# A change to a kernel

A Trainium2 kernel in Tile. Each change is traced through the code before it is run; then its result is given, and at the end why.

## The inputs

From the reference program:

~~~python
D_MODEL = 1024
BATCH = 1
SEQ = 512
DEPTH = 1
CHUNK = 64
MIX_WIDTH = D_MODEL
CONV_W = MIX_WIDTH // 2
LRU_W = MIX_WIDTH - CONV_W
N_CONV_HEADS = 8
N_LRU_HEADS = 8
CONV_HD = CONV_W // N_CONV_HEADS
LRU_HD = LRU_W // N_LRU_HEADS
SHORT_CONV_K = 3
LRU_CONV_K = 4
LRU_C = 8.0
N_IN = 3 * CONV_W + 2 * LRU_W
PEER_HEADS = 8
PEER_TOPK = 16
N_KEYS = 128
N_EXPERTS = N_KEYS * N_KEYS
PEER_DK = 128
PEER_DK_HALF = PEER_DK // 2
PEER_BLOCK = 128
EPS = 1e-6
Q_BLOCK = 128
A_HEADS = 8
A_HEAD_DIM = 64
A_WIDTH = A_HEADS * A_HEAD_DIM
B_HEADS = 8
B_Q_RANK = 256
B_KV_RANK = 128
B_NOPE = 64
B_ROPE = 32
B_V_DIM = 64
B_WIDTH = B_HEADS * B_V_DIM
ROPE_BASE = 10000.0
FFN_HIDDEN = 2816
NORM_EPS = 1e-6
NEG_INF = -1e30
IN_SIZES = (A_WIDTH, A_WIDTH, A_WIDTH, A_HEADS, B_Q_RANK, B_KV_RANK, B_ROPE, D_MODEL, D_MODEL)
IN_WIDTH = 3 * A_WIDTH + A_HEADS + B_Q_RANK + B_KV_RANK + B_ROPE + 2 * D_MODEL
_drawn_inputs = setup_inputs
def setup_inputs(seed=0):
    out = dict(first_inputs(seed))
    for name, value in second_inputs(seed + 1).items():
        if name != "x":
            out[name + "_2"] = value
    return out
def setup_inputs(seed=0):
    import zlib
    import numpy as np
    out = dict(_drawn_inputs(seed))
    spreads = {}
    factors = {'norm1_g': 4.772,
     'conv_b_b': 2.77,
     'b_r': 8.0,
     'b_i': 8.0,
     'gn_a': 8.0,
     'gn_b': 8.0,
     'norm2_g': 6.252,
     'norm_mix_g_2': 3.368,
     'q_a_norm_g_2': 8.0,
     'kv_a_norm_g_2': 8.0,
     'b_gate_2': 8.0,
     'norm_ffn_g_2': 6.956}
    for name, (base, spread) in spreads.items():
        noise = np.random.default_rng([zlib.crc32(name.encode()), seed]).standard_normal(out[name].shape)
        drawn = base * np.exp(spread * noise) if base else spread * noise
        out[name] = __import__('jax').numpy.asarray(drawn.astype(out[name].dtype))
    for name, factor in factors.items():
        out[name] = (out[name] * factor).astype(out[name].dtype)
    return out
~~~

## The kernel

This version passes the check below. Parts that the changes do not touch are left out, as marked.

~~~python
from contextlib import ExitStack
import numpy as np
import concourse.bass as bass
import concourse.tile as tile
from concourse import mybir
F32 = mybir.dt.float32
F32R = mybir.dt.float32r
F16 = mybir.dt.float16
I32 = mybir.dt.int32
U32 = mybir.dt.uint32
AF = mybir.ActivationFunctionType
ALU = mybir.AluOpType
AX = mybir.AxisListType
PSUM = bass.MemoryType.PSUM
DRAM = bass.MemoryType.DRAM
P = 128
T = 512
D = 1024
KT = D // P
TD = 384
RING = 22
SP = 66
U_EVERY = 3.5
G_EVERY = 4
W_ACT = 1.0
W_BOTH = 4.3
W_V = 1.9
LAST = 3
NE = 128
TB = 16
NTB = TD // TB
W_IN = (0, 1, 4, 5, 2, 3, 6, 7, 8, 9)
HEADS = {7: (0, 4, 5, 6, 7), 16: (1, 2), 19: (3,)}
GATE_A = (1, 4, 5, 7)
GATE_B = (1, 3, 5, 6)
EPS = 1e-6
NEG = -3.0e38
FF = 2816
FT = FF // P
ROWS = [16 // (a + 1) for a in range(16)]
STARTS = [sum(ROWS[:a]) for a in range(16)]
NCAND = sum(ROWS)
VECS = [("c", 8), ("b_ada", 48), ("norm1", 8), ("norm2", 8), ("final", 8), ("tap_a", 12), ("tap_b", 16),
# ... lines 44 to 46 left out
VOFF = {}
# ... lines 48 to 51 left out
NV = _o
class K:
    def __init__(self, tc, a, ctx):
        self.tc, self.nc, self.a, self.ctx = tc, tc.nc, a, ctx
    def pool(self, name, bufs=1, space=None, ctx=None, side=None):
        kw = {} if space is None else {"space": space}
        if side:
            kw["side"] = side
        if space is not DRAM:
            kw["reuse_waits"] = "tile"
        return (ctx or self.ctx).enter_context(self.tc.tile_pool(name=name, bufs=bufs, **kw))
    def v(self, name, i=0, n=1):
        o, w = VOFF[name]
        return self.vec[:, o + i:o + i + n]
    def after(self, ins, before):
        self.tc.add_manual_dep(ins.ins, before.ins.name, mybir.DependencyInfo(
            mybir.DependencyClass.NoSync, mybir.DependencyReason.SCHED_ONLY), reason="pace")
    def split(self, hi, lo, src, eng=None):
        self.nc.scalar.activation(hi, src, AF.Copy)
        (eng or self.nc.vector).tensor_tensor(lo, src, hi.bitcast(F32), op=ALU.subtract)
    def wload(self, src, cols):
        raw = self.rawp.tile([P, 2048], F32, name="raw")
        self.nc.sync.dma_start(raw[:, :cols], src)
        return raw
    def wsplit(self, raw, pool=None, name=None, bufs=2, eng=None):
        cols = raw.shape[1]
        if pool is None:
            hi = self.whp.tile([P, 1024], F32R, name="whi")
            lo = self.wlp.tile([P, 1024], F32R, name="wlo")
        else:
            hi, lo = [pool.tile([P, cols], F32R, name=name + x, bufs=bufs) for x in "hl"]
        self.split(hi[:, :cols], lo[:, :cols], raw, eng)
        return hi, lo
    def mm3(self, out, trip, start=True, stop=True):
        nc = self.nc
        n = len(trip)
        first = None
        for i, (wh, wl, xh, xl) in enumerate(trip):
            ins = nc.tensor.matmul(out, wh, xh, start=start and i == 0, stop=False)
            first = first or ins
            nc.tensor.matmul(out, wh, xl, start=False, stop=False)
            nc.tensor.matmul(out, wl, xh, start=False, stop=stop and i == n - 1)
        return first
    def proj(self, blocks, kt, xh, xl, fn, psp, nb=256, m=P, tag="mm", ntok=T, behind=(), pre=None, eng=None, order=None):
        n = 0
        xh, xl = [x if isinstance(x, list) else [x[:, k] for k in range(kt)] for x in (xh, xl)]
        for i, src in enumerate(blocks):
            raw = pre if i == 0 and pre is not None else self.wload(src, kt * nb)
            g = max(1, 1024 // nb)
            ws = []
            for k0 in range(0, kt, g):
                kn = min(g, kt - k0)
                h, l = self.wsplit(raw[:, k0 * nb:(k0 + kn) * nb], eng=eng)
                ws += [(h[:, i * nb:(i + 1) * nb], l[:, i * nb:(i + 1) * nb]) for i in range(kn)]
            for j in range(nb // m):
                ps = psp(n) if callable(psp) else psp.tile([P, T], F32, name="mm", tag=tag)
                s = slice(j * m, (j + 1) * m)
                first = self.mm3(ps[:m, :ntok], [(ws[k][0][:, s], ws[k][1][:, s], xh[k][:, :ntok], xl[k][:, :ntok])
                                                 for k in order or range(kt)])
                if n < len(behind):
                    self.after(first, behind[n])
                fn(n, ps)
                n += 1
    def stat(self, st, sq, first, last, tts=range(T // P)):
        nc = self.nc
        for tt in tts:
            ins = nc.tensor.matmul(st[:, tt:tt + 1], sq[:, tt * P:(tt + 1) * P], self.ones[:, :1],
                             start=first and tt == 0, stop=last and tt == tts[-1], skip_group_check=True)
        return ins
    def sumsq(self, st, n, src, acc, sq, eng=None):
        nc = self.nc
        sq = acc if n == 0 else sq
        nc.scalar.activation(sq, src, AF.Square)
        if 0 < n < KT - 1:
            (eng or nc.vector).tensor_tensor(acc, acc, sq, op=ALU.add)
        if n >= KT - 2:
            self.stat(st, acc if n < KT - 1 else sq, n == KT - 2, n == KT - 1)
    def rstd(self, out, st, n):
        nc = self.nc
        nc.vector.tensor_scalar(out, st, 1.0 / n, EPS, op0=ALU.mult, op1=ALU.add)
        nc.vector.reciprocal(out, out)
        nc.scalar.activation(out, out, AF.Sqrt)
    def bcast(self, out, tok, tts=range(T // P)):
        for tt in tts:
            ins = self.nc.tensor.transpose(out[:, tt * P:(tt + 1) * P], tok[:, tt:tt + 1].to_broadcast([P, P]),
                                           self.ident)
        return ins
    def build(self):
        nc, tc, a = self.nc, self.tc, self.a
        cp = self.pool("const")
        self.rawp = self.pool("raw", 3)
# ... lines 143 to 145 left out
        self.vec = cp.tile([P, NV], F32, name="vec")
        nc.sync.dma_start(self.vec, a["vec"])
        self.ones = cp.tile([P, P], F32, name="ones")
        nc.vector.memset(self.ones, 1.0)
        jp = cp.tile([P, P], I32, name="jp")
        nc.gpsimd.iota(jp, pattern=[[1, P]], base=0, channel_multiplier=-1)
        self.ident = cp.tile([P, P], F32, name="ident")
        nc.vector.tensor_scalar(self.ident, jp, 0.0, None, op0=ALU.is_equal)
        self.ada = cp.tile([P, 6, KT], F32, name="ada")
        self.A1 = cp.tile([P, KT], F32, name="A1")
        self.A2 = cp.tile([P, KT], F32, name="A2")
        dp = self.pool("x1d", 1, DRAM)
        self.x1d = dp.tile([P, KT, T], F32, name="x1d")
        self.csd = dp.tile([P, T], F32, name="csd")
        self.resd = dp.tile([P, KT, T], F32, name="resd")
        self.hh = hp.tile([P, KT, T], F32R, name="hh")
        self.hl = hp.tile([P, KT, T], F32R, name="hl")
        self.rt = cp.tile([P, 3, 4], F32, name="rt")
        self.fm = cp.tile([P, KT], F32, name="fm")
        nc.vector.tensor_tensor(self.fm, self.v("final", 0, 8), self.v("nmix", 0, 8), op=ALU.mult)
        self.h2g = cp.tile([P, D], F32, name="h2g")
        self.first()
        self.peer()
        self.second()
    def log1p(self, out, e, s, s2, acc):
        nc = self.nc
        nc.vector.tensor_scalar(acc, e, 2.0, None, op0=ALU.add)
        nc.vector.reciprocal(acc, acc)
        nc.vector.tensor_tensor(s, e, acc, op=ALU.mult)
        nc.vector.tensor_tensor(s2, s, s, op=ALU.mult)
        nc.vector.tensor_scalar(acc, s2, 2.0 / 17, 2.0 / 15, op0=ALU.mult, op1=ALU.add)
        for n in (13, 11, 9, 7, 5, 3, 1):
            nc.vector.tensor_tensor(acc, acc, s2, op=ALU.mult)
            nc.vector.tensor_scalar(acc, acc, 2.0 / n, None, op0=ALU.add)
        nc.vector.tensor_tensor(out, acc, s, op=ALU.mult)
    def first(self):
        nc, tc, a = self.nc, self.tc, self.a
        with ExitStack() as ctx:
            sp = self.pool("f1", 1, ctx=ctx)
            wk = self.pool("f2", 2, ctx=ctx)
            xres = self.pool("x0", 1, None, ctx, "right").tile([P, KT, T], F32, name="xres")
            psp = self.pool("fps", 3, PSUM, ctx)
            pst = self.pool("fst", 1, PSUM, ctx)
            psr = self.pool("fpr", 2, PSUM, ctx)
            hh, hl = self.hh, self.hl
            y = sp.tile([P, 8, T], F32, name="y")
            rg = sp.tile([P, 4, T], F32, name="rg")
            ig = sp.tile([P, 4, T], F32, name="ig")
            th = sp.tile([P, 4, T], F32, name="th")
            def ada_part(part, bufs=None):
                acc = wk.tile([P, D], F32, name="acc", bufs=1) if part else \
                    rg[:, :2].rearrange("p a t -> p (a t)")
                for q in range(4):
                    if bufs is None:
                        raw = (th, rg, ig)[(4 * part + q) % 3]
                    else:
                        raw = bufs[q] if q < len(bufs) else self.rawp.tile([P, 4, T], F32, name="raw")
                    raw = raw.rearrange("p a t -> p (a t)")
                    (nc.gpsimd if bufs is None else nc.sync).dma_start(
                        raw.rearrange("p (k n) -> p k n", k=2), a["w_ada"][part, :, 2 * q:2 * q + 2])
                    for k in range(2):
                        s = raw[:, k * D:(k + 1) * D]
                        sc = cact[:, 2 * q + k:2 * q + k + 1]
                        if bufs is None:
                            nc.scalar.activation(s if q or k else acc, s, AF.Copy, scale=sc)
                            if q or k:
                                nc.gpsimd.tensor_tensor(acc, acc, s, op=ALU.add)
                        elif q or k:
                            self.row = nc.vector.scalar_tensor_tensor(acc, s, sc, acc, op0=ALU.mult, op1=ALU.add)
                        else:
                            nc.vector.tensor_scalar(acc, s, sc, None, op0=ALU.mult)
                return lambda *order: ada_sum(part, acc, *order)
            def ada_sum(part, acc, order=None):
                ps = pst.tile([P, KT], F32, name="adp")
                for j0, j1 in ((0, 2), (2, KT)) if part == 0 else ((0, KT),):
                    for j in range(j0, j1):
                        ins = nc.tensor.matmul(ps[:, j:j + 1], acc[:, j * P:(j + 1) * P], self.ones[:, :1],
                                               start=True, stop=True)
                        if order and j == 0:
                            self.after(ins, order)
                    ins = nc.vector.tensor_tensor(self.ada[:, part, j0:j1], ps[:, j0:j1],
                                                  self.v("b_ada", part * 8 + j0, j1 - j0), op=ALU.add)
                    self.row = self.row if j0 else ins
            cact = sp.tile([P, KT], F32, name="cact")
            nc.scalar.activation(cact, self.v("c", 0, 8), AF.Silu)
            for k in range(0, KT, 4):
                nc.sync.dma_start(xres[:, k:k + 4], a["xT"][:, k:k + 4])
            ada_part(1, [y[:, :4], y[:, 4:], rg, ig])()
            nc.vector.scalar_tensor_tensor(self.A1, self.ada[:, 1], 1.0, self.v("norm1", 0, 8),
                                           op0=ALU.add, op1=ALU.mult)
            st = pst.tile([P, 4], F32, name="st")
            sacc = sp.tile([P, T], F32, name="sacc")
            for k in range(KT):
                self.sumsq(st, k, xres[:, k], sacc, wk.tile([P, T], F32, name="sq"), nc.gpsimd)
            rt = sp.tile([P, 4], F32, name="rt")
            self.rstd(rt, st, D)
            R1 = psr.tile([P, T], F32, name="R", tag="R")
# ... lines 243 to 256 left out
            pre = self.rawp.tile([P, 2048], F32, name="raw")
            first = nc.sync.dma_start(pre, a["w_in"][W_IN[0]])
            nl = sp.tile([P, 8, 4], F32, name="nl")
# ... lines 260 to 270 left out
            wrh = sp.tile([P, 8 * P], F32R, name="wrh")
            wrl = sp.tile([P, 8 * P], F32R, name="wrl")
            self.split(wrh, wrl, wri, nc.gpsimd)
            sel = sp.tile([P, 2], F32, name="sel")
# ... lines 275 to 278 left out
            def conv(out, xp, taps, n, bias=None):
                if bias is None:
                    nc.vector.tensor_scalar(out, xp[:, n - 1:n - 1 + T], taps[:, n - 1:n], None, op0=ALU.mult)
                else:
                    nc.vector.tensor_scalar(out, xp[:, n - 1:n - 1 + T], taps[:, n - 1:n], bias,
                                            op0=ALU.mult, op1=ALU.add)
                for k in range(n - 1):
                    nc.vector.scalar_tensor_tensor(out, xp[:, k:k + T], taps[:, k:k + 1], out,
                                                   op0=ALU.mult, op1=ALU.add)
            def zfn(n, ps):
                if n < 4:
                    xp = wk.tile([P, T + 3], F32, name="xp")
                    nc.vector.memset(xp[:, :3], 0.0)
                    nc.scalar.activation(xp[:, 3:], ps, AF.Copy)
                    xh = wk.tile([P, T], F32, name="xh")
                    conv(xh, xp, self.v("tap_b", 4 * n, 4), 4, self.v("conv_b", n))
                    xhh = wk.tile([P, T], F32R, name="xhh")
                    xhl = wk.tile([P, T], F32R, name="xhl")
                    self.split(xhh, xhl, xh)
                    for g, (dst, b) in enumerate(((rg, "b_r"), (ig, "b_i"))):
                        pr = psr.tile([P, T], F32, name="pr", tag="R")
                        w = slice((g * 4 + n) * P, (g * 4 + n + 1) * P)
                        self.mm3(pr, [(wrh[:, w], wrl[:, w], xhh, xhl)])
                        nc.scalar.activation(dst[:, n], pr, AF.Sigmoid, bias=self.v(b, n))
                    nc.vector.tensor_tensor(ig[:, n], ig[:, n], xh, op=ALU.mult)
                    if n == 3:
                        lru()
                elif n < 8:
                    ge = wk.tile([P, T], F32, name="ge")
                    nc.scalar.activation(ge, ps, AF.Gelu_apprx_tanh)
                    nc.vector.tensor_tensor(y[:, n], y[:, n], ge, op=ALU.mult)
                    if n in HEADS:
                        head_stats(HEADS[n])
                else:
                    c, w = divmod(n - 8, 3)
                    if w == 0:
                        gcs[c] = wk.tile([P, T], F32, name="gc")
                        nc.scalar.activation(gcs[c], ps, AF.Copy)
                    elif w == 1:
                        xp = wk.tile([P, T + 3], F32, name="xp")
                        nc.vector.memset(xp[:, :2], 0.0)
                        nc.vector.tensor_tensor(xp[:, 2:2 + T], gcs[c], ps, op=ALU.mult)
                        cv = wk.tile([P, T], F32, name="cv")
                        conv(cv, xp, self.v("tap_a", 3 * c, 3), 3)
                        gcs[c] = cv
                    else:
                        nc.vector.tensor_tensor(y[:, c], gcs[c], ps, op=ALU.mult)
                        if n in HEADS:
                            head_stats(HEADS[n])
            def lru():
# ... lines 329 to 332 left out
                for c in range(4):
                    a2 = wk.tile([P, T], F32, name="a2")
# ... lines 335 to 341 left out
            def head_stats(cs):
                n = len(cs)
                hs = pst.tile([P, n, 4, 2], F32, name="hs", tag="hs", bufs=1)
                for i, c in enumerate(cs):
                    sq = wk.tile([P, T], F32, name="sq")
                    nc.scalar.activation(sq, y[:, c], AF.Square)
                    for tt in range(4):
                        nc.tensor.matmul(hs[:, i, tt], sq[:, tt * P:(tt + 1) * P], sel, start=True, stop=True)
                r = wk.tile([P, n, 4, 2], F32, name="hr")
                self.rstd(r, hs, 64)
                for i, c in enumerate(cs):
                    rr = wk.tile([P, 4, 2, 64], F32, name="hrr")
                    nc.scalar.activation(rr, r[:, i, :, :, None].to_broadcast([P, 4, 2, 64]), AF.Copy)
                    R = psr.tile([P, T], F32, name="R", tag="R")
                    for tt in range(4):
                        nc.tensor.transpose(R[:, tt * P:(tt + 1) * P], rr[:, tt].rearrange("p h d -> p (h d)"),
                                            self.ident)
                    g = self.v("gn_a", c) if c < 4 else self.v("gn_b", c - 4)
                    nc.vector.scalar_tensor_tensor(y[:, c], y[:, c], g, R, op0=ALU.mult, op1=ALU.mult)
            for i in W_IN:
                self.proj([a["w_in"][i]], KT, hh, hl, lambda n, ps: zfn(2 * i + n, ps), psp,
                          pre=pre if i == W_IN[0] else None,
                          eng=nc.gpsimd if i in W_IN[:2] else None)
                if i == 1:
                    for part in (2, 4, 3):
                        ada_part(part)()
                    part5 = ada_part(5)
            nc.vector.scalar_tensor_tensor(self.A2, self.ada[:, 4], 1.0, self.v("norm2", 0, 8),
                                           op0=ALU.add, op1=ALU.mult)
            for c in range(KT):
                self.split(hh[:, c], hl[:, c], y[:, c])
            st2 = pst.tile([P, 4], F32, name="st2", tag="st")
            def ofn(n, ps):
                nc.vector.scalar_tensor_tensor(xres[:, n], ps, self.ada[:, 2, n:n + 1], xres[:, n],
                                               op0=ALU.mult, op1=ALU.add)
                self.sumsq(st2, n, xres[:, n], sacc, wk.tile([P, T], F32, name="sq"))
            self.proj([a["w_out"][i] for i in range(4)], KT, hh, hl, ofn, psp,
                      order=(4, 5, 6, 7, 0, 1, 2, 3))
            nc.sync.dma_start(self.x1d, xres)
            rt2 = sp.tile([P, 4], F32, name="rt2")
            self.rstd(rt2, st2, D)
            R2 = psr.tile([P, T], F32, name="R", tag="R")
            part5(self.bcast(R2, rt2))
            hg = th[:, :2].rearrange("p a (b t) -> p (a b) t", t=P)
            for k in range(KT):
                t = wk.tile([P, T], F32, name="t")
                nc.vector.scalar_tensor_tensor(t, xres[:, k], self.A2[:, k:k + 1], R2, op0=ALU.mult, op1=ALU.mult)
                b = self.ada[:, 3, k:k + 1]
                nc.scalar.activation(hh[:, k], t, AF.Identity, bias=b)
                nc.vector.scalar_tensor_tensor(hl[:, k], t, b, hh[:, k].bitcast(F32), op0=ALU.add, op1=ALU.subtract)
                if TD < T:
                    nc.vector.tensor_scalar(hg[:, k], t[:, TD:], b, None, op0=ALU.add)
                    if k % 4 == 3:
                        tp = psr.tile([P, T], F32, name="tp", tag="R")
                        for j in range(4):
                            nc.tensor.transpose(tp[:, j * P:(j + 1) * P], hg[:, k - 3 + j], self.ident)
                        nc.scalar.activation(self.h2g[:, (k - 3) * P:(k + 1) * P], tp, AF.Copy)
    def topk(self, tile_i, sc, tkp, consts, res):
        nc = self.nc
        stc, wtc, btc = consts
        s1 = tkp.tile([P, 16, 16], F32, name="s1")
        ix = tkp.tile([P, 16, 16], U32, name="ix")
# ... lines 404 to 418 left out
        cand = tkp.tile([P, 8, NCAND], F32, name="cand")
# ... lines 420 to 427 left out
        bv = tkp.tile([P, 8, 16], F32, name="bv")
        bp = tkp.tile([P, 8, 16], U32, name="bp")
# ... lines 430 to 441 left out
        e = tkp.tile([P, 16, 8], F32, name="e")
# ... lines 443 to 445 left out
        sm = tkp.tile([P, 8], F32, name="sm")
# ... lines 447 to 450 left out
        pos = tkp.tile([P, 16, 8], F16, name="pos")
        nc.vector.tensor_copy(pos, bp.rearrange("p h k -> p k h"))
        ij = tkp.tile([P, 2, 16, 8], F16, name="ij")
        nc.vector.tensor_copy(ij, ix.rearrange("p (h c) r -> p c r h", c=2))
        di = tkp.tile([P, 16, 8], F16, name="di")
# ... lines 456 to 459 left out
        ge = tkp.tile([P, 16, P], F16, name="ge")
        nc.vector.tensor_tensor(ge, pf[:, None, :].to_broadcast([P, 16, P]), stc, op=ALU.is_ge)
        m = tkp.tile([P, 16, P], F16, name="m")
        def tree(out):
            for n in (8, 4, 2):
                nc.vector.tensor_tensor(m[:, :n], m[:, :n], m[:, n:2 * n], op=ALU.add)
            nc.vector.tensor_tensor(out, m[:, 0], m[:, 1], op=ALU.add)
        def by_head(x):
            return x[:, :, None, :].to_broadcast([P, 16, 16, 8])
# ... lines 469 to 474 left out
        bb = tkp.tile([P, P], F16, name="bb")
# ... lines 476 to 483 left out
    def peer(self):
        nc, tc, a = self.nc, self.tc, self.a
        hh, hl = self.hh, self.hl
        NT = TD // P
        with ExitStack() as ctx:
            gd = self.pool("gdram", 1, DRAM, ctx)
            gdram = gd.tile([NTB, P, P, TB], F32, name="gdram")
# ... lines 491 to 496 left out
            def u_step(e, eng=None):
# ... lines 498 to 501 left out
                ps = pact.tile([P, TD], F32, name="act")
                self.mm3(ps, [(hi[:, k], lo[:, k], hh[:, k, :TD], hl[:, k, :TD]) for k in range(KT)])
                if e < SP:
                    r = pers.tile([P, TD], F32, name="sp", bufs=2)
                    nc.scalar.activation(r, ps, AF.Gelu)
                    nc.sync.dma_start(actd[e], r)
                else:
                    r = rp.tile([P, TD], F32, name="ring", bufs=RING)
                    nc.scalar.activation(r, ps, AF.Gelu)
                    ring[e] = r
            def act(e):
                if e >= SP:
                    return ring.pop(e)
                r = pers.tile([P, TD], F32, name="sp", bufs=2)
                nc.sync.dma_start(r, actd[e])
                return r
            gres = {n: pers.tile([P, P], F32, name="gr" + n) for n in "ijg"}
            gidx = pers.tile([P, P], I32, name="gidx")
            dots = pers.tile([P, P], F32, name="dots")
            grp = self.pool("grow", 3, ctx=ctx)
            coef = [None]
            acc = [None]
            def behind(ins):
                if coef[0] is not None:
                    self.after(ins, coef[0])
            def gather(n, k):
                row = grp.tile([P, D], F32, name="row")
                nc.gpsimd.indirect_dma_start(out=row, out_offset=None, in_=a[n],
                                             in_offset=bass.IndirectOffsetOnAxis(ap=gidx[:, k:k + 1], axis=0))
                return row
# ... lines 532 to 548 left out
            actd = gd.tile([max(SP, 1), P, TD], F32, name="actd")
            scd = gd.tile([T // P, P, 16 * P], F32, name="scd")
            with ExitStack() as pctx:
# ... lines 552 to 554 left out
                kh = kp.tile([P, 8, 256], F32R, name="kh")
                kl = kp.tile([P, 8, 256], F32R, name="kl")
                raw = self.wload(a["keys"], 2048)
                self.split(kh.rearrange("p a b -> p (a b)"), kl.rearrange("p a b -> p (a b)"), raw)
                qh = kp.tile([P, 8, T], F32R, name="qh")
                ql = kp.tile([P, 8, T], F32R, name="ql")
                def qfn(n, ps):
                    self.split(qh[:, n], ql[:, n], ps)
                self.proj([a["w_q"][i] for i in range(4)], KT, hh, hl, qfn, pps, tag="pps")
                tr = stp.tile([P, 4, T], F32, name="tr", tag="scst")
# ... lines 565 to 567 left out
                hpi = kp.tile([P, 1], F32, name="hpi")
# ... lines 569 to 571 left out
                for tt in reversed(range(T // P)):
                    s = slice(tt * P, (tt + 1) * P)
                    sc = stp.tile([P, 16 * P], F32, name="scst")
                    for hp in range(4):
                        ps = pps.tile([P, T], F32, name="scp", tag="pps")
# ... lines 577 to 582 left out
            with ExitStack() as pctx:
# ... lines 584 to 589 left out
                stc = kp.tile([P, 16, P], F16, name="stc")
                wtc = kp.tile([P, 16, P], F16, name="wtc")
                btc = kp.tile([P, 16, P], F16, name="btc")
# ... lines 593 to 596 left out
                io32 = kp.tile([P, P], I32, name="io32")
                nc.gpsimd.iota(io32, pattern=[[1, P]], base=0, channel_multiplier=0)
                iota4 = kp.tile([P, P, 4], F16, name="iota4")
                nc.vector.tensor_copy(iota4, io32[:, :, None].to_broadcast([P, P, 4]))
                def scores(tt):
                    sc = scp.tile([P, 16, P], F32, name="sc")
                    nc.sync.dma_start(sc.rearrange("p a b -> p (a b)"), scd[tt])
                    return sc
                def gates(tt, res):
                    pt = pps.tile([P, 3, P], F32, name="pt", tag="pps")
                    for n, x in enumerate("ijg"):
                        nc.tensor.transpose(pt[:, n], res[x], self.ident)
                    it = tkp.tile([P, 2, P], F16, name="it", bufs=2)
                    nc.vector.tensor_copy(it, pt[:, :2])
                    gs = tkp.tile([P, P], F32, name="gs", bufs=2)
                    nc.vector.tensor_scalar(gs, pt[:, 2], 2048.0, None, op0=ALU.mult)
                    gt = tkp.tile([P, 2, P], F16, name="gt", bufs=2)
# ... lines 614 to 616 left out
                    for b in range(P // TB):
                        stage = ohp.tile([P, P, TB], F32, name="stage")
                        for half in range(2):
                            t0 = b * TB + half * 8
                            def bc(x):
                                return x[:, t0:t0 + 8].rearrange("p (g t) -> p g t", t=4)[:, :, None, :] \
                                    .to_broadcast([P, 2, P, 4])
                            io = iota4[:, None].to_broadcast([P, 2, P, 4])
                            oj, oi, oa = [ohp.tile([P, 2, P, 4], F16, name=x) for x in ("oj", "oi", "oa")]
# ... lines 626 to 629 left out
                            for q in range(2):
                                ps = pgs.tile([P, 4, P], F32, name="pg")
# ... lines 632 to 639 left out
                def chain():
# ... lines 641 to 643 left out
                    for n, tt in enumerate(order):
                        res = gres if tt == NT else {n: tkp.tile([P, P], F32, name="tr" + n, bufs=2) for n in "ijg"}
# ... lines 646 to 650 left out
                        else:
                            gf = tkp.tile([P, P], F32, name="gf")
# ... lines 653 to 674 left out
            outs = [[pout.tile([P, 512], F32, name=f"po{tt}{d}") for tt in range(NT)] for d in range(2)]
            vraw = {}
            G = {}
            late = []
            def v_step(e):
# ... lines 680 to 682 left out
                if e % 8 == 0:
                    G[0] = vp.tile([P, NTB, 8, TB], F32, name="G")
                    nc.sync.dma_start(G[0], gdram[:, :, e:e + 8, :].rearrange("b j i t -> j b i t"))
                c = vp.tile([P, TD], F32, name="cf")
# ... lines 687 to 689 left out
                ch = vp.tile([P, TD], F32R, name="ch", bufs=LAST)
                cl = vp.tile([P, TD], F32R, name="cl", bufs=LAST)
                self.split(ch, cl, c)
                vh, vl = self.wsplit(vraw[0][:, z:z + D])
                def half(d):
                    w = slice(d * 512, (d + 1) * 512)
                    for tt in range(NT):
                        s = slice(tt * P, (tt + 1) * P)
                        self.mm3(outs[d][tt], [(ch[:, s], cl[:, s], vh[:, w], vl[:, w])],
                                 start=e == 0, stop=e == NE - 1)
# ... lines 700 to 704 left out
            acc[0] = epi.tile([P, D], F32, name="acc")
# ... lines 706 to 721 left out
            def evac(d):
                ot.clear()
                for tt in range(NT):
                    o = epi.tile([P, 512], F32, name="ot", bufs=2 * NT)
                    self.evac = nc.scalar.activation(o, outs[d][tt], AF.Copy)
                    ot.append(o)
                if TD < T:
                    ot.append(acc[0][:, d * 512:(d + 1) * 512])
            def turn(k):
                x1 = x2[k] = epi.tile([P, T], F32, name="x1", bufs=6)
                nc.sync.dma_start(x1, self.x1d[:, k])
                tp = pact.tile([P, T], F32, name="tpo", tag="act")
# ... lines 734 to 757 left out
        rest = two_pi
# ... lines 759 to 776 left out
    def attend(self, q, k, v, nq, scale, bias, out, row, pools):
        nc = self.nc
        wk, pss, pst, psv, unit = pools
        ph, pl = unit("ph").bitcast(F32R), unit("pl").bitcast(F32R)
        for qt in range(nq):
            n = (qt + 1) * P
            s = slice(qt * P, n)
            S = pss.tile([P, T], F32, name="S")
# ... lines 785 to 787 left out
            lg = wk.tile([P, T], F32, name="lg", bufs=5)
            sm = wk.tile([P, 4], F32, name="sm", bufs=5)
# ... lines 790 to 796 left out
            pt = pst.tile([P, 4, P], F32, name="pt", tag="pt")
# ... lines 798 to 800 left out
        o = psv.tile([P, T], F32, name="o", tag="o")
# ... lines 802 to 808 left out
    def second(self):
        nc, tc, a = self.nc, self.tc, self.a
        hh, hl, x2 = self.hh, self.hl, self.x2
        NQ = T // P
        dr = self.pool("sdram", 1, DRAM)
        n8d = dr.tile([8, T], F32, name="n8d")
        gated = dr.tile([16, P, T], F32, name="gated")
        up = self.pool("sU", 1, None, None, "right")
        with ExitStack() as octx:
# ... lines 818 to 825 left out
            def unit(tag):
                return up.tile([P, 4, T], F32, name="u" + tag, tag=tag)
            def bank(n):
                pool, tag = ((pss, "S"), (psm, "mm"), (pss, "S"), (psg, "g"), (pst, "pt"), (pst, "pt"))[n % 6]
                return pool.tile([P, T], F32, name="mm", tag=tag)
            cs = op.tile([P, T], F32, name="cs")
            nc.sync.dma_start(cs, self.csd)
            E = op.tile([P, 96], F32, name="E")
            nc.vector.tensor_copy(E, self.ident[:, :96])
            nc.vector.tensor_copy(E[96:, 64:96], self.ident[96:, 96:])
            mA = op.tile([P, T], F32, name="mA")
            mB = op.tile([P, T], F32, name="mB")
# ... lines 838 to 853 left out
            st = psx.tile([P, 2, NQ], F32, name="st", tag="x")
# ... lines 855 to 864 left out
            Rr = op.tile([P, T], F32, name="Rr")
            Rp = psx.tile([P, T], F32, name="Rp", tag="x")
# ... lines 867 to 870 left out
            cqn = [op.tile([P, 2, T], F32R, name=f"cqn{i}") for i in range(2)]
            ckn = [op.tile([P, T], F32R, name=f"ckn{i}") for i in range(2)]
            ks = [[op.tile([P, T], F32R, name=f"k{i}{n}") for i in range(2)] for n in range(2)]
            c8, n8 = ub[:8, 2], ub[:8, 3]
            cT = op.tile([P, NQ, 8], F32, name="cT")
            yf = op.tile([P, 4, T], F32, name="yf")
            def rope(t, ps):
                nc.vector.tensor_tensor(t, cs, ps, op=ALU.mult)
                o = psx.tile([P, T], F32, name="ro", tag="x")
                nc.tensor.matmul(o[:96], E, t, start=True, stop=True)
                return o
            cqs = []
            def norm(tiles, g, n, dst):
                st = psv.tile([P, 4], F32, name="stn", tag="o")
# ... lines 885 to 888 left out
                r = wk.tile([P, 4], F32, name="nr")
                self.rstd(r, st, n)
                R = psv.tile([P, T], F32, name="Rn", tag="o")
# ... lines 892 to 896 left out
            def forget(sp):
                z = ua[:8, 3]
                nc.vector.tensor_scalar(z, sp[:8], self.v("b_forget")[:8], None, op0=ALU.add)
                p = psx.tile([P, NQ, 8], F32, name="zT", tag="x")
# ... lines 901 to 908 left out
                p = psx.tile([P, T], F32, name="lf", tag="x")
# ... lines 910 to 915 left out
                p = psx.tile([P, NQ, 8], F32, name="cTp", tag="x")
# ... lines 917 to 939 left out
            def gate_tiles():
                def fn(n, ps):
                    t = wk.tile([P, T], F32, name="gt", tag="t3", bufs=3)
                    nc.vector.tensor_tensor(t, Rr, ps, op=ALU.mult)
                    nc.sync.dma_start(gated[gi[0]], t)
                    gi[0] += 1
                for i in range(8):
                    self.proj([a["w_in2"][8 + i]], KT, hh, hl, fn, psg, tag="g", behind=self.anchor)
                    yield
# ... lines 949 to 959 left out
            def qk(dst, scale):
                def fn(n, ps):
                    t = wk.tile([P, T], F32, name="qt", tag="t3", bufs=3)
                    nc.vector.scalar_tensor_tensor(t, ps, scale, Rr, op0=ALU.mult, op1=ALU.mult)
                    self.split(dst[n][0], dst[n][1], t)
                return fn
            def va_proj(blk):
# ... lines 967 to 971 left out
                for tt in range(NQ):
# ... lines 973 to 975 left out
                    t = wk.tile([P, 256], F32, name="vt", tag="t3", bufs=3)
                    nc.vector.tensor_scalar(t, ps[:, :256], rt[:, 2, tt:tt + 1], None, op0=ALU.mult)
                    self.split(va[blk][0][:, tt], va[blk][1][:, tt], t)
            for half in range(2):
# ... lines 980 to 986 left out
                for h in range(4 * half, 4 * half + 4):
                    pr, row = h // 2, 64 * (h % 2)
                    pq = pr - 2 * half
                    if h == 0:
                        nb = psx.tile([P, T], F32, name="nb", tag="x")
                        nc.tensor.matmul(nb, self.ident[:8, h:h + 1].to_broadcast([8, P]), n8, start=True, stop=True)
                    else:
                        nb = wk.tile([P, T], F32, name="nb")
                        nc.sync.dma_start(nb, n8d[h:h + 1].to_broadcast([P, T]))
                    def bias(qt, b):
                        n = (qt + 1) * P
                        nc.vector.scalar_tensor_tensor(b[:, :n], nb[:, :n], cT[:, qt, h:h + 1], mA[:, T - n:],
                                                       op0=ALU.add, op1=ALU.add)
                        return b[:, :n]
# ... lines 1001 to 1019 left out
            for tt in range(NQ):
                s = slice(tt * P, (tt + 1) * P)
                ps = psm.tile([P, T], F32, name="mm")
                self.mm3(ps, [(ckn[0][:, s], ckn[1][:, s], h[:, :512], l[:, :512])])
                self.split(vb[0][:, tt], vb[1][:, tt], ps)
            for hd in range(8):
# ... lines 1026 to 1028 left out
                ps = psm.tile([P, T], F32, name="mm")
# ... lines 1030 to 1036 left out
                ps = psm.tile([P, T], F32, name="mm")
# ... lines 1038 to 1078 left out
        Rp = psv.tile([P, T], F32, name="xR", tag="o")
        self.bcast(Rp, self.rt[:, 0])
        nc.scalar.activation(Rx, Rp, AF.Copy)
        st = psx.tile([P, 4], F32, name="fst", tag="x")
        def ofn(n, ps):
            r = ur[:, n % 2]
            nc.sync.dma_start(r, self.resd[:, n])
            nc.vector.scalar_tensor_tensor(r, r, self.v("final", n), Rx, op0=ALU.mult, op1=ALU.mult)
            nc.vector.tensor_tensor(hm[n], r, ps, op=ALU.add)
            self.sumsq(st, n, hm[n], us[:, 2], us[:, n % 2])
            g = self.v("nffn", n)
            nc.scalar.activation(hh[:, n], hm[n], AF.Copy, scale=g)
            nc.vector.scalar_tensor_tensor(hl[:, n], hm[n], g, hh[:, n].bitcast(F32),
                                           op0=ALU.mult, op1=ALU.subtract)
# ... lines 1093 to 1095 left out
        rt = tp.tile([P, 4], F32, name="frt")
        self.rstd(rt, st, D)
        Rp = psv.tile([P, T], F32, name="fR", tag="o")
        self.bcast(Rp, rt)
        Rf = tp.tile([P, T], F32, name="Rf")
        nc.scalar.activation(Rf, Rp, AF.Copy)
        slots = [u[:, i].bitcast(F32R) for u in [unit(x) for x in ("ph", "pl", "0", "1", "2", "3")] for i in range(4)]
        slots += [tp.tile([P, T], F32R, name=f"ah{i}") for i in range(2 * FT - len(slots))]
        ah = [slots[::2], slots[1::2]]
        sil = [None, None]
        def gfn(n, ps):
            t = wk.tile([P, T], F32, name="ft", bufs=3)
            nc.vector.tensor_tensor(t, Rf, ps, op=ALU.mult)
            if n % 2 == 0:
                sil[1] = nc.scalar.activation(t, t, AF.Silu)
                sil[0] = t
            else:
                nc.vector.tensor_tensor(t, t, sil[0], op=ALU.mult)
                self.split(ah[0][n // 2], ah[1][n // 2], t)
        self.proj([a["w_gu"][i] for i in range(FT)], KT, hh, hl, gfn, bank)
        st3 = psx.tile([P, 4], F32, name="ost", tag="x")
        sacc = tp.tile([P, T], F32, name="sacc")
        rt3 = tp.tile([P, 4], F32, name="ort")
        wd = [tp.tile([P, 3 * P], F32R, name=f"wd{i}") for i in range(2)]
        self.after(nc.scalar.activation(rt3, self.ones[:, :4], AF.Sqrt), sil[1])
        def down(ps, w, half, k0, k1, s):
            h, l = w
            return self.mm3(ps[:, s], [(h[:, (k - k0) * P:(k - k0 + 1) * P], l[:, (k - k0) * P:(k - k0 + 1) * P],
                                 ah[0][half * 11 + k][:, s], ah[1][half * 11 + k][:, s]) for k in range(k0, k1)],
                     start=half == 0 and k0 == 0, stop=half == 1 and k0 == 8)
        def groups(n, own=None):
            for half in range(2):
                raw = self.wload(a["w_dn"][n, half], 1408)
                for k0, k1 in ((0, 8), (8, 11)):
                    w = own if own and half and k0 else None
                    if w:
                        self.split(w[0], w[1], raw[:, k0 * P:k1 * P])
                    yield w or self.wsplit(raw[:, k0 * P:k1 * P]), half, k0, k1
        for n in range(KT - 1):
# ... lines 1135 to 1138 left out
            self.sumsq(st3, n, hm[n], sacc, wk.tile([P, T], F32, name="sq"))
        n = KT - 1
        sq = wk.tile([P, T], F32, name="sq")
        hs = [slice(0, T // 2), slice(T // 2, T)]
        pss2 = [bank(n + i) for i in range(2)]
        def finish(i):
            s, tts = hs[i], range(2 * i, 2 * i + 2)
            nc.vector.tensor_tensor(hm[n][:, s], hm[n][:, s], pss2[i][:, s], op=ALU.add)
            nc.scalar.activation(sq[:, s], hm[n][:, s], AF.Square)
            marks.append(self.stat(st3, sq, False, True, tts))
            self.rstd(rt3[:, 2 * i:2 * i + 2], st3[:, 2 * i:2 * i + 2], D)
            R3 = psv.tile([P, T], F32, name="oR", tag="o")
            marks.append(self.bcast(R3, rt3, tts))
            return R3
        def scale(i, R3):
            s = hs[i]
            for k in range(KT):
                nc.vector.scalar_tensor_tensor(hm[k][:, s], hm[k][:, s], self.v("nfin", k), R3[:, s],
                                               op0=ALU.mult, op1=ALU.mult)
                if k % 2:
                    nc.sync.dma_start(a["out"][k - 1:k + 1, :, s].rearrange("k p t -> p k t"),
                                      uv[k // 4][:, k % 4 - 1:k % 4 + 1, s])
        gs = list(groups(n, wd))
        marks = []
        for i in range(2):
# ... lines 1164 to 1167 left out
            scale(i, finish(i))
def _blocks(w, nb):
    k, n = w.shape
    return np.ascontiguousarray(w.reshape(k // P, P, n // nb, nb).transpose(2, 1, 0, 3)).reshape(n // nb, P, -1)
def _cols(v):
    return np.asarray(v).reshape(-1, P).T
INV_FREQ = [1.0, 0.5623413324356079, 0.3162277638912201, 0.17782793939113617, 0.10000000149011612,
# ... lines 1175 to 1177 left out
def layout(i):
# ... lines 1179 to 1183 left out
    def put(name, m):
        c, w = VOFF[name]
        vec[:m.shape[0], c:c + w] = m
# ... lines 1187 to 1206 left out
    put("invf", np.tile(np.asarray(INV_FREQ, f), 8)[:, None])
# ... lines 1208 to 1251 left out
def kernel(**inputs):
# ... lines 1253 to 1256 left out
    aps = {n: nc.dram_tensor(f"in_{n}_dram", x.shape, mybir.dt.from_np(x.dtype), kind="ExternalInput").ap()
           for n, x in arrays.items()}
    aps["out"] = nc.dram_tensor("out_0_dram", (KT, P, T), F32, kind="ExternalOutput").ap()
# ... lines 1260 to 1266 left out
~~~

## The check

Each version is built for the chip and then run in the instruction-level simulator with its race detector on. The run must end, and the outputs must be finite and agree with the reference within bounds. A version can fail by a data race, a semaphore race, a deadlock, NaN or inf, wrong values, a read of memory that it has not written, or a refusal by the build. The simulator fills memory that was never written with NaN and refuses most reads of bytes that still belong to an earlier tile. Tile gives a tile its slot at its first write; tiles of one tag take their slots in the order in which the code first writes them, while other ready work may be reordered; a deadlock over slots is found when the kernel is built.

## Change 1, to the kernel above

~~~diff
--- before.py
+++ after.py
@@ -33,6 +33,7 @@
 HEADS = {7: (0, 4, 5, 6, 7), 16: (1, 2), 19: (3,)}
 GATE_A = (1, 4, 5, 7)
 GATE_B = (1, 3, 5, 6)
+ADA_IN = {2: (2, 2), 3: (2, 2), 6: (2, 1), 7: (2, 1), 8: (2, 0)}
 EPS = 1e-6
 NEG = -3.0e38
 FF = 2816
@@ -92,8 +93,9 @@
             nc.tensor.matmul(out, wh, xl, start=False, stop=False)
             nc.tensor.matmul(out, wl, xh, start=False, stop=stop and i == n - 1)
         return first
-    def proj(self, blocks, kt, xh, xl, fn, psp, nb=256, m=P, tag="mm", ntok=T, behind=(), pre=None, eng=None, order=None):
+    def proj(self, blocks, kt, xh, xl, fn, psp, nb=256, m=P, tag="mm", ntok=T, behind=(), pre=None, eng=None, order=None, last=0):
         n = 0
+        order = order or range(kt)
         xh, xl = [x if isinstance(x, list) else [x[:, k] for k in range(kt)] for x in (xh, xl)]
         for i, src in enumerate(blocks):
             raw = pre if i == 0 and pre is not None else self.wload(src, kt * nb)
@@ -103,14 +105,24 @@
                 kn = min(g, kt - k0)
                 h, l = self.wsplit(raw[:, k0 * nb:(k0 + kn) * nb], eng=eng)
                 ws += [(h[:, i * nb:(i + 1) * nb], l[:, i * nb:(i + 1) * nb]) for i in range(kn)]
+            pss = [None] * (nb // m)
+            n0 = n
+            def part(j, ks):
+                s = slice(j * m, (j + 1) * m)
+                if ks[0] == order[0]:
+                    pss[j] = psp(n0 + j) if callable(psp) else psp.tile([P, T], F32, name="mm", tag=tag)
+                first = self.mm3(pss[j][:m, :ntok],
+                                 [(ws[k][0][:, s], ws[k][1][:, s], xh[k][:, :ntok], xl[k][:, :ntok]) for k in ks],
+                                 start=ks[0] == order[0], stop=ks[-1] == order[-1])
+                if ks[0] == order[0] and n0 + j < len(behind):
+                    self.after(first, behind[n0 + j])
+            cut = kt - last if last and i == 0 else 0
+            if cut:
+                for j in range(nb // m):
+                    part(j, order[:cut])
             for j in range(nb // m):
-                ps = psp(n) if callable(psp) else psp.tile([P, T], F32, name="mm", tag=tag)
-                s = slice(j * m, (j + 1) * m)
-                first = self.mm3(ps[:m, :ntok], [(ws[k][0][:, s], ws[k][1][:, s], xh[k][:, :ntok], xl[k][:, :ntok])
-                                                 for k in order or range(kt)])
-                if n < len(behind):
-                    self.after(first, behind[n])
-                fn(n, ps)
+                part(j, order[cut:])
+                fn(n, pss[j])
                 n += 1
     def stat(self, st, sq, first, last, tts=range(T // P)):
         nc = self.nc
@@ -192,37 +204,39 @@
             rg = sp.tile([P, 4, T], F32, name="rg")
             ig = sp.tile([P, 4, T], F32, name="ig")
             th = sp.tile([P, 4, T], F32, name="th")
-            def ada_part(part, bufs=None):
+            def ada_row(acc, s, k):
+                sc = cact[:, k:k + 1]
+                if k:
+                    self.row = nc.vector.scalar_tensor_tensor(acc, s, sc, acc, op0=ALU.mult, op1=ALU.add)
+                else:
+                    nc.vector.tensor_scalar(acc, s, sc, None, op0=ALU.mult)
+            def ada_part(part, bufs):
                 acc = wk.tile([P, D], F32, name="acc", bufs=1) if part else \
                     rg[:, :2].rearrange("p a t -> p (a t)")
                 for q in range(4):
-                    if bufs is None:
-                        raw = (th, rg, ig)[(4 * part + q) % 3]
-                    else:
-                        raw = bufs[q] if q < len(bufs) else self.rawp.tile([P, 4, T], F32, name="raw")
+                    raw = bufs[q] if q < len(bufs) else self.rawp.tile([P, 4, T], F32, name="raw")
                     raw = raw.rearrange("p a t -> p (a t)")
-                    (nc.gpsimd if bufs is None else nc.sync).dma_start(
-                        raw.rearrange("p (k n) -> p k n", k=2), a["w_ada"][part, :, 2 * q:2 * q + 2])
+                    nc.sync.dma_start(raw.rearrange("p (k n) -> p k n", k=2), a["w_ada"][part, :, 2 * q:2 * q + 2])
                     for k in range(2):
-                        s = raw[:, k * D:(k + 1) * D]
-                        sc = cact[:, 2 * q + k:2 * q + k + 1]
-                        if bufs is None:
-                            nc.scalar.activation(s if q or k else acc, s, AF.Copy, scale=sc)
-                            if q or k:
-                                nc.gpsimd.tensor_tensor(acc, acc, s, op=ALU.add)
-                        elif q or k:
-                            self.row = nc.vector.scalar_tensor_tensor(acc, s, sc, acc, op0=ALU.mult, op1=ALU.add)
-                        else:
-                            nc.vector.tensor_scalar(acc, s, sc, None, op0=ALU.mult)
-                return lambda *order: ada_sum(part, acc, *order)
-            def ada_sum(part, acc, order=None):
+                        ada_row(acc, raw[:, k * D:(k + 1) * D], 2 * q + k)
+                return lambda: ada_sum(part, acc)
+            def ada_rest():
+                bufs = [x[:, 2 * i:2 * i + 2].rearrange("p a t -> p (a t)") for x in (th, rg) for i in range(2)]
+                for n, part in enumerate((2, 4, 3, 5)):
+                    i = 2 * (n % 2)
+                    acc = ig[:, i:i + 2].rearrange("p a t -> p (a t)")
+                    for k in range(KT):
+                        nc.gpsimd.dma_start(bufs[k % 4], a["w_ada"][part, :, k])
+                        ada_row(acc, bufs[k % 4], k)
+                        if k == KT - 1:
+                            ada_sum(part, acc)
+                        yield
+            def ada_sum(part, acc):
                 ps = pst.tile([P, KT], F32, name="adp")
                 for j0, j1 in ((0, 2), (2, KT)) if part == 0 else ((0, KT),):
                     for j in range(j0, j1):
-                        ins = nc.tensor.matmul(ps[:, j:j + 1], acc[:, j * P:(j + 1) * P], self.ones[:, :1],
-                                               start=True, stop=True)
-                        if order and j == 0:
-                            self.after(ins, order)
+                        nc.tensor.matmul(ps[:, j:j + 1], acc[:, j * P:(j + 1) * P], self.ones[:, :1],
+                                         start=True, stop=True)
                     ins = nc.vector.tensor_tensor(self.ada[:, part, j0:j1], ps[:, j0:j1],
                                                   self.v("b_ada", part * 8 + j0, j1 - j0), op=ALU.add)
                     self.row = self.row if j0 else ins
@@ -358,14 +372,16 @@
                                             self.ident)
                     g = self.v("gn_a", c) if c < 4 else self.v("gn_b", c - 4)
                     nc.vector.scalar_tensor_tensor(y[:, c], y[:, c], g, R, op0=ALU.mult, op1=ALU.mult)
+            rest = ada_rest()
+            def ada_steps(n):
+                for _ in range(n):
+                    next(rest, None)
             for i in W_IN:
-                self.proj([a["w_in"][i]], KT, hh, hl, lambda n, ps: zfn(2 * i + n, ps), psp,
-                          pre=pre if i == W_IN[0] else None,
+                def fn(n, ps):
+                    zfn(2 * i + n, ps)
+                    ada_steps(ADA_IN.get(i, (0, 0))[n])
+                self.proj([a["w_in"][i]], KT, hh, hl, fn, psp, pre=pre if i == W_IN[0] else None,
                           eng=nc.gpsimd if i in W_IN[:2] else None)
-                if i == 1:
-                    for part in (2, 4, 3):
-                        ada_part(part)()
-                    part5 = ada_part(5)
             nc.vector.scalar_tensor_tensor(self.A2, self.ada[:, 4], 1.0, self.v("norm2", 0, 8),
                                            op0=ALU.add, op1=ALU.mult)
             for c in range(KT):
@@ -375,13 +391,14 @@
                 nc.vector.scalar_tensor_tensor(xres[:, n], ps, self.ada[:, 2, n:n + 1], xres[:, n],
                                                op0=ALU.mult, op1=ALU.add)
                 self.sumsq(st2, n, xres[:, n], sacc, wk.tile([P, T], F32, name="sq"))
+                ada_steps(2)
             self.proj([a["w_out"][i] for i in range(4)], KT, hh, hl, ofn, psp,
-                      order=(4, 5, 6, 7, 0, 1, 2, 3))
+                      order=(4, 5, 6, 7, 0, 1, 2, 3), last=1)
             nc.sync.dma_start(self.x1d, xres)
             rt2 = sp.tile([P, 4], F32, name="rt2")
             self.rstd(rt2, st2, D)
             R2 = psr.tile([P, T], F32, name="R", tag="R")
-            part5(self.bcast(R2, rt2))
+            self.bcast(R2, rt2)
             hg = th[:, :2].rearrange("p a (b t) -> p (a b) t", t=P)
             for k in range(KT):
                 t = wk.tile([P, T], F32, name="t")
~~~

### Trace

1. Hunks in order.
 - `ADA_IN` is a new table from a `w_in` block index to two step counts.
 - `proj` gains `last=0`, makes `order` concrete, and moves the matmuls into `part(j, ks)`. For block 0 it may open both PSUM tiles before either is finished (tag `mm`, pool `fps`, 3 slots).
 - `ada_part` loses its `bufs is None` branch and its `order` argument. `ada_row` and the generator `ada_rest` are added, using `th` and `rg` as four [P,1024] landing buffers and halves of `ig` as `acc`. `ada_sum` loses `order`.
 - The `W_IN` loop calls `ada_steps` after each `zfn`, and the bulk call at `i == 1` goes.
 - `ofn` adds `ada_steps(2)`, the `w_out` projection passes `last=1`, and `part5` goes.

2. `proj` with `last=0`. `cut = kt - last if last and i == 0 else 0` gives 0, so the first loop is skipped and `part(j, order[0:])` runs with the whole order, followed at once by `fn(n, pss[j])`. Here `ks[0] == order[0]` holds, so a tile is taken, `start` is True and `stop` is True. Could `i` have been overwritten by the comprehension `for i in range(kn)`? A comprehension has its own scope, so `i == 0` still means the block. Callable `psp` receives `n0 + j`, which equals the old `n` because `n0 = n` is taken before the j loop and `n` grows by one per j. `behind[n0 + j]` matches in the same way. Both `range` and tuple accept slices.

3. `proj` with `last=1`, kt=8, order (4,5,6,7,0,1,2,3). Block 0 has cut=7.
 - `part(0, (4,5,6,7,0,1,2))` takes tile j=0 with start True; `ks[-1]`=2 differs from 3, so stop is False. `part(1, ...)` does likewise with a second tile.
 - `part(0, (3,))` has `ks[0]`=3, not 4: no new tile, start False, stop True; then `fn(0, pss[0])`. The j=1 case repeats this with `fn(1, pss[1])`.
 - Blocks 1 to 3 have cut=0.
 Each output receives all eight k once, three products each.

4. Two groups are open at once. The Trainium skill's PSUM page warns that a second `first_mm` in the same bank and quadrant clears the first group's bits. Each `mm` tile is [P,512] F32, 2048 bytes, a whole bank, and the two tiles occupy different slots of the three in `fps`. The clear for j=1 therefore cannot reach j=0.

5. Can holding two `mm` slots deadlock? The block waits for `hh[:, 3]`, which waits for `self.split(hh[:, c], hl[:, c], y[:, c])` at c=3, which waits for `head_stats((3,))` at n=19. That function takes `hs` from `pst` and `R` from `psr`, never `mm`. The `mm` tile of n=19 is read by `nc.vector.tensor_tensor(y[:, c], gcs[c], ps, ...)` before that, and the tile of n=18 earlier still. First-write order j=0, j=1 is code order. The two weight pairs were already live together before (`ws` holds all eight k), so `whp` and `wlp` are asked for no further slot. There is no circle.

6. Step count. `W_IN` visits 0,1,4,5,2,3,6,7,8,9. Blocks 0,1,4,5 and 9 find `(0, 0)`. Block 2 gives 4 steps, 3 gives 4 (sum 8), 6 gives 3 (11), 7 gives 3 (14), 8 gives 2 (16). Parts run as (2, 4, 3, 5), eight steps each:
 - part 2 is summed at step 8, on the second call of block 3;
 - part 4 at step 16, on the first call of block 8;
 - `ofn` adds 2 for each of 8 calls: part 3 ends at n=3, part 5 at n=7.
 Is `ada_sum` run on the last step? It stands before `yield` at k=7, so the eighth `next` includes it.

7. Readers of these parts. `self.A2` reads `self.ada[:, 4]` after the `W_IN` loop: written. `ofn` reads `self.ada[:, 2, n:n + 1]`: written since block 3. `b = self.ada[:, 3, k:k + 1]` comes after all of `ofn`: written. Part 5 is complete before `first` returns, so every later reader follows it. The adaptive columns lose no producer.

8. Buffers by hand. `bufs` = th[0:2], th[2:4], rg[0:2], rg[2:4]; each rearranges to [P,1024], equal to D. The old source `a["w_ada"][part, :, 2q:2q+2]` filled "p (k n)" with k=2, so `[part, :, k]` is one [P,1024] row block: the shapes agree. Part 2: k=0 lands in th[0:2] and `tensor_scalar` initialises ig[0:2] with `cact[:, 0:1]`; k=4 refills th[0:2] after its reader at k=0; k=7 uses rg[2:4]. Part 4 accumulates in ig[2:4]; part 3 returns to ig[0:2], whose reader was part 2's matmuls. Every reuse goes through views of the same tiles, which Tile orders by access history, including the wait of the `nc.gpsimd` DMA for the vector read.

9. Is `lru` still using `th`, `rg` or `ig`? `lru()` is called in `zfn(3)`, inside block 1, and the first ada step follows `zfn(4)` in block 2. Code order puts all its accesses first, and Tile keeps the overlap ordered. The body of `lru` is partly left out, but its later product is taken from `y[:, n]` in the printed `n < 8` branch, not from the three buffers. At the far end, `hg = th[:, :2]` is written after part 5's last row; its reads of th[0:2] (k=0, k=4) are earlier in code and tracked too.

10. `ada_sum` and PSUM. `adp` is one slot of `pst`, and each part's matmuls are read by vector adds before the next part's first write. `st2` accumulates under tag `st`, in a different bank, so the `adp` matmuls issued between its two `stat` calls (part 5's come after the last) clear nothing there. Pool tags stay `st`, `adp`, `hs`: with 3 of `fps` and 2 of `fpr`, 8 banks as before.

11. Operands. `scalar_tensor_tensor(acc, s, sc, acc, ...)` has SBUF F32 inputs starting at partition 0 and a [P,1] scalar; the Trainium skill's VectorE page makes a hang depend on two SBUF inputs starting in different quadrants, which is not so here. The removed `activation` and gpsimd add took no foreign waits with them: their results fed only `acc`. The sums change rounding only, in F32. SBUF does not grow.

12. Names. `fn` captures `i`, but is called within its own iteration. `part5` and `order` for ada have no remaining printed use. The call for part 0 is among omitted lines (243 to 256), so its arguments cannot be read; the kept part-0 branches with `bufs` fit the new signature. `self.row` is now also moved by `ada_row`; its printed uses are only assignments.

13. Weighing. The riskiest new access is the overwrite of `th` and `rg` by late DMAs; it closes with `lru()` being emitted at `n == 3`, before any `ada_steps`, on tracked tiles. The split accumulation closes with `start=ks[0] == order[0], stop=ks[-1] == order[-1]`. No fault was found on the printed lines; what remains is the omitted part-0 call. The forecast is a pass.

Verdict before the run: it passes the check (chance of passing: 90 in 100).

### Result

The version passed the check. It also gave the right result on a Trainium2 chip.

## Why change 1 passed

A near version read memory that it had not written, or went out of bounds:

~~~text
RuntimeError: Attempt to read data for sbuf tensor ada_78 (id: 10) accessed memory that's uninitialized
~~~

From that version to this one:

~~~diff
--- before.py
+++ after.py
@@ -229,6 +229,7 @@
                         nc.gpsimd.dma_start(bufs[k % 4], a["w_ada"][part, :, k])
                         ada_row(acc, bufs[k % 4], k)
+                        if k == KT - 1:
+                            ada_sum(part, acc)
                         yield
-                    ada_sum(part, acc)
             def ada_sum(part, acc):
                 ps = pst.tile([P, KT], F32, name="adp")
~~~

The weak place is the count of generator steps. The printed loops call `next(rest, None)` exactly 32 times: 16 inside the `W_IN` loop and 16 in `ofn`, for four parts of eight rows. Because `if k == KT - 1: ada_sum(part, acc)` stands before `yield`, each part's sum is emitted on its own eighth step. Part 4 ends on step 16, in block 8, ahead of the line that reads `self.ada[:, 4]` for `self.A2`. Part 5 ends on step 32, the last.

In the near version `ada_sum` stood after the inner loop, so it needed one more `next`. Part 4's sum then came on step 17, inside the first `ofn`, after `self.A2` in code order, and part 5's sum needed a 33rd call that never comes. The message names `ada_78` as uninitialized. The `self.A2` read is likely the one refused, since the message gives no instruction.

The deciding rule comes from the code, as plain generator semantics: code after a `yield` runs only at the following `next`. That a read of unwritten SBUF is refused comes from the check and the message. The version also gave the right result on the chip; no chip run of the near version is shown.

The trace in hindsight. The forecast was right. Step 6 decided it: it asked whether `ada_sum` runs on the last step and placed the sums at steps 8, 16, 24 and 32, which recount correctly; step 7 matched them to their readers.

Step 10 is false in "the `adp` matmuls issued between its two `stat` calls": those calls come at n=6 and n=7, while the sums fall at n=3 and after the second call, so none lies between. Step 12 is false in "its printed uses are only assignments": `self.row if j0 else ins` reads it. Step 1 is false in saying that `ada_part` loses "its `order` argument": its signature was `ada_part(part, bufs=None)`, and only the lambda that it returned took `*order`.

Step 9 rested partly on the left-out body of `lru`, step 12 on the left-out part 0 call; the pass settles both, along with the slot question of step 5.

To carry over. When straight-line work is turned into a generator stepped from other loops, count the `next` calls and check that the result-writing line stands before the last `yield` that is reached, ahead of its first reader in code order.
